# A change to a kernel

A Trainium2 kernel in raw Bass. Each change is traced through the code before it is run; then its result is given, and at the end why.

## The inputs

From the reference program:

~~~python
D_MODEL = 1024
BATCH = 1
SEQ = 256
DEPTH = 2
HEAD_DIM = 64
ROT_DIM = HEAD_DIM // 4
ROPE_THETA = 500000.0
NORM_EPS = 1e-6
NEG_INF = -1e30
MOBA_HEADS = 8
MOBA_BLOCK = 256
MOBA_TOPK = 3
MOBA_Q_CHUNK = 32
NSA_HEADS = 8
NSA_KV_HEADS = 2
NSA_GROUP = NSA_HEADS // NSA_KV_HEADS
NSA_CMP_LEN = 32
NSA_CMP_STRIDE = 16
NSA_CMP_HIDDEN = 256
NSA_SEL_BLOCK = 64
NSA_SEL_TOPK = 16
NSA_WINDOW = 512
NSA_Q_CHUNK = 32
NSA_FORCE = 1e4
DIFF_HEADS = 8
DIFF_QK_DIM = HEAD_DIM
DIFF_V_DIM = 2 * HEAD_DIM
DIFF_Q_CHUNK = 128
FFN_HIDDEN = -(-8 * D_MODEL // (3 * 256)) * 256
MOBA_W = MOBA_HEADS * HEAD_DIM
NSA_Q_W = NSA_HEADS * HEAD_DIM
NSA_KV_W = 3 * 2 * NSA_KV_HEADS * HEAD_DIM
NSA_GATE_W = 3 * NSA_HEADS
SPARSE_IN = 3 * MOBA_W + NSA_Q_W + NSA_KV_W + NSA_GATE_W
SPARSE_SPLITS = [MOBA_W, 2 * MOBA_W, 3 * MOBA_W, 3 * MOBA_W + NSA_Q_W, 3 * MOBA_W + NSA_Q_W + NSA_KV_W]
SPARSE_OUT = MOBA_W + NSA_Q_W
DIFF_OUT = DIFF_HEADS * DIFF_V_DIM
GRID_W = 64
CTX_LEN = 256
def setup_inputs(seed=0):
    out = dict(first_inputs(seed))
    for name, value in second_inputs(seed + 1).items():
        if name != "x":
            out[name + "_2"] = value
    return out
def setup_inputs(seed=0):
    import zlib
    import numpy as np
    out = dict(_drawn_inputs(seed))
    spreads = {}
    factors = {'attn_norm': 4.057,
     'moba_q_norm': 8.0,
     'moba_k_norm': 8.0,
     'nsa_q_norm': 8.0,
     'nsa_k_norm': 8.0,
     'nsa_cmp_pos': 7.296,
     'diff_q_norm': 8.0,
     'diff_k_norm': 8.0,
     'diff_out_norm': 5.885,
     'ctx_2': 4.216,
     'norm_g_2': 4.592,
     'pool_scale_2': 8.0,
     'attn_q_g_2': 28.529,
     'attn_k_g_2': 27.093,
     'final_g_2': 8.243}
    for name, (base, spread) in spreads.items():
        noise = np.random.default_rng([zlib.crc32(name.encode()), seed]).standard_normal(out[name].shape)
        drawn = base * np.exp(spread * noise) if base else spread * noise
        out[name] = __import__('jax').numpy.asarray(drawn.astype(out[name].dtype))
    for name, factor in factors.items():
        out[name] = (out[name] * factor).astype(out[name].dtype)
    return out
~~~

## The kernel

This version passes the check below. Parts that the changes do not touch are left out, as marked.

~~~python
from contextlib import ExitStack
import numpy as np
import concourse.bass as bass
from concourse import mybir
F32 = mybir.dt.float32
F32R = mybir.dt.float32r
BF16 = mybir.dt.bfloat16
I32 = mybir.dt.int32
ALU = mybir.AluOpType
ACT = mybir.ActivationFunctionType
AX = mybir.AxisListType.X
P = 128
D = 1024
S = 256
TT = S // P
# ... lines 16 to 18 left out
HD = 64
HD2 = 128
SP_IN = 2840
NCMP = 15
# ... lines 23 to 78 left out
def build(nc, x, c, positions, ada_w, ada_b, attn_norm, ffn_norm, ffn_w_gate, ffn_w_up, ffn_w_down,
# ... lines 80 to 85 left out
    with stack:
# ... lines 87 to 89 left out
        def sem(name):
            if name not in sems:
                sems[name] = stack.enter_context(nc.semaphore(name))
            return sems[name]
# ... lines 94 to 102 left out
        ring = sb("ring", [P, 2, 2048])
        modrow = sb("modrow", [P, 6, 256])
# ... lines 105 to 123 left out
        stat = sb("stat", [P, 64])
# ... lines 125 to 143 left out
        def wk(a, n):
            return work[:, a:a + n]
        ident = const("ident")
        D_BANKS = (4, 5, 6, 2)
        ADA_BANK = 7
        H_BANKS = (2, 0, 1, 3)
        HIDDEN_BANKS = (0, 2, 4)
        TO_ROWS, TO_HIDDEN = (6, 0, 1, 3), (6, 3, 2, 4)
# ... lines 152 to 161 stand in the diff
        final_g = wk(8192, D)
        r0 = wk(0, TT * SP_IN).rearrange("p (t n) -> p t n", t=TT)
        kd0 = wk(5680, 2048).rearrange("p (t y g n) -> p t y g n", t=TT, y=4, g=2)
        qt0 = wk(7728, 5120).rearrange("p (r n) -> p r n", r=20)
        blk = wk(12848, 1024).rearrange("p (s k n) -> p s k n", s=2, k=16)
        cmp_s = wk(5680, 256).rearrange("p (t h n) -> p t h n", t=TT, h=8)
        cmp_T = wk(5936, 256).rearrange("p (t n) -> p t n", t=TT)
        hidr = work[0:64, 6192:6448]
        hidT = wk(6448, 128).rearrange("p (k n) -> p k n", k=2)
        vbd = wk(6576, 512)
        r1 = wk(0, TT * 3072).rearrange("p (t n) -> p t n", t=TT)
        qt1 = wk(6144, 4096).rearrange("p (r n) -> p r n", r=16)
        kvc = wk(0, 2048).rearrange("p (t n) -> p t n", t=TT)
        kvl = wk(2048, 2048).rearrange("p (t n) -> p t n", t=TT)
# ... lines 176 to 181 left out
        def seg(name, kind, srcs, count, width=1024):
# ... lines 183 to 199 left out
        for s_ in range(2):
# ... lines 201 to 214 left out
        def unit_source(s_, i):
            kind = s_["kind"]
# ... lines 217 to 230 left out
        CMP_RAW = by_name["out0"]["base"]
# ... lines 232 to 242 left out
        for s_ in segs:
# ... lines 244 to 249 left out
        for s_ in segs:
            if s_["kind"] in ("pair", "up"):
# ... lines 252 to 256 left out
        VECTORS = 24
        RING_UNITS = 4 * VECTORS
        adaw = [ada_w[0], ada_w[1], ada_w_2[0], ada_w_2[1]]
        adab = [ada_b[0:1], ada_b[1:2], ada_b_2[0:1], ada_b_2[1:2]]
        w1c = nsa_cmp_w1[0].rearrange("s l d e -> s (l d) e").rearrange("s (k p) e -> s p k e", p=P)
        def ring_at(g, j):
# ... lines 263 to 296 stand in the diff
        for kind_ in PANEL_KIND:
            act_count.append(act_count[-1] + (2 if kind_ == "rows" else 0))
            dve_count.append(dve_count[-1] + (2 if kind_ == "rows" else 4))
        PANEL_SEGS = ["in0_2", "in0_0", "in0_1", "out0", "down0", "in1_0", "in1_1", "in1_2", "out1", "down1",
                      "pool0", "down20", "pool1", "down21", "kvc", "q3", "kvl", "out3", "down3"]
        panel_end = [by_name[n_]["base"] + by_name[n_]["count"] for n_ in PANEL_SEGS]
        gate_psum, gate_copied = sem("gate_psum"), sem("gate_copied")
        NORMS = [(0, 0, 0), (0, 0, 1), (0, 1, 0), (0, 1, 1), (0, 2, 0), (0, 2, 1), (1, 2, 0), (1, 2, 1),
                 (1, 3, 0), (0, 3, 0), (0, 3, 1)]
        RESIDUALS_BEFORE = [0, 1, 2, 3, 4, 5, 6, 7, 8, 8, 9, 10]
        GATES = [(0, 0, 0), (0, 0, 1), (1, 0, 0), (1, 0, 1), (2, 0, 0), (2, 0, 1), (2, 1, 0), (2, 1, 1), (3, 0, 0), (3, 0, 1)]
# ... lines 308 to 310 left out
        T_BANKS = [TO_HIDDEN if n in (1, 3, 5, 7, 10) else TO_ROWS for n in range(len(NORMS))]
        PLAIN = (4, 6)
        def q_groups(stage):
            if stage == 0:
                def src(r, t):
# ... lines 316 to 328 left out
            k = [([src[:, t, h * P:(h + 1) * P] for src in (kvc, kvl) for t in range(TT)], kt3[:, h, :]) for h in range(4)]
# ... lines 330 to 332 left out
        def att(stage):
# ... lines 334 to 337 left out
            a.taken, a.mixed = sem(f"a{stage}_taken"), sem(f"a{stage}_mixed")
            a.steps = {0: 12, 1: 8, 3: 8}[stage]
# ... lines 340 to 346 stand in the diff
            if stage == 1:
                a.mix = wk(base, 2 * a.width).rearrange("p (b m n) -> p b m n", b=2, m=1)
                base += 2 * a.width
            a.pt = wk(base, 2 * a.maps * a.width).rearrange("p (b m n) -> p b m n", b=2, m=a.maps)
            a.scale = float(HD2 if stage == 3 else HD) ** -0.5
            return a
        ATT = {n: att(n) for n in (0, 1, 3)}
# ... lines 354 to 378 left out
        def _(sp):
# ... lines 380 to 392 left out
            def weight_dma(s_, i):
                u = s_["base"] + i
                before = raw_at(u) - 4
                if before >= CMP_RAW + 4:
                    sp.wait_ge(lo_ready, 2 * (before - 4 + 1))
                elif before >= CMP_RAW:
                    sp.wait_ge(cmp_used, (before - CMP_RAW) // 2 + 1)
                elif before >= 0:
                    sp.wait_ge(lo_ready, 2 * (before + 1))
                dst = raw_view(u)[:, 0:unit_width(s_)].rearrange("p (k n) -> p k n", k=unit_split(s_))
                sp.dma_start(dst, unit_source(s_, i)).then_inc(raw_landed(u)[0], 16)
            def compression_dma(j):
                before = CMP_RAW + j - 4
                sp.wait_ge(lo_ready, 2 * (before + 1))
                slot = (CMP_RAW + j) % 4
                dst = wraw[:, slot, :].rearrange("p (k e) -> p k e", k=8)
                sp.dma_start(dst, w1c[j % 2][:, (j // 2) * 8:(j // 2 + 1) * 8, :]).then_inc(raw_full[slot], 16)
            sp.wait_ge(ring_used, 4)
# ... lines 411 to 433 left out
            sp.dma_start(final_g, final_g_2.rearrange("(a n) -> a n", a=1).to_broadcast([P, D])).then_inc(sem("final_landed"), 16)
# ... lines 435 to 441 left out
        def _(act):
# ... lines 443 to 445 left out
            step_no = [0]
# ... lines 447 to 449 left out
            def link(ins):
                chained[0] += 1
                ins.then_inc(chain, 1)
                act.wait_ge(chain, chained[0])
            def ring_fill(upto):
                while ring_next[0] < min(upto, RING_UNITS):
                    ring_dma(act, ring_next[0])
# ... lines 457 to 469 stand in the diff
                if u >= 2:
                    act.wait_ge(unit_done, u - 1)
                if s_["kind"] == "down":
# ... lines 473 to 499 left out
            def stream(name, hold_last=False):
# ... lines 501 to 507 stand in the diff
                    if s_["kind"] != "down":
# ... lines 509 to 516 stand in the diff
                act.wait_ge(dve_emptied, dve_count[panel + 1])
                for v, q in zip(views, squares_of(views, sq)):
                    nc.scalar.activation(q, v, ACT.Square).then_inc(head_squares, 1)
            def row_segment(name, hold_last=True, ada=False, heads=None, beside=None, own=False):
                s_ = by_name[name]
                for i in range(s_["count"]):
                    if ada:
                        ada_step()
                    if not (hold_last and i == s_["count"] - 1) and not (own and i >= s_["count"] - 2):
                        split_unit(s_["base"] + i + 2)
                    if i == 0 and heads is not None:
                        square_heads(*heads)
                    if beside is not None:
                        beside(i)
# ... lines 531 to 540 left out
            def norm_rows():
                n = norm_no[0]
                norm_no[0] += 1
                strm = NORMS[n][0] if n < len(NORMS) else 0
# ... lines 545 to 555 left out
            def norm_columns():
                n = norm_no[0] - 1
                strm, l, f = NORMS[n]
                for b in (1, 3):
# ... lines 560 to 562 left out
                    for k in (2 * b, 2 * b + 1):
                        shift = 0.0 if n in PLAIN else modT[:, l, strm, f, 0, k:k + 1]
                        ins = nc.scalar.activation(full[:, k, :], ps[:, T_BANKS[n][b], (k % 2) * S:(k % 2 + 1) * S], ACT.Identity,
                                                   bias=shift, scale=modA[:, l, strm, f, k:k + 1])
# ... lines 567 to 587 left out
            def attention(stage, beside=None):
                a = ATT[stage]
                def exps(i):
# ... lines 591 to 596 left out
                    for m in range(2):
# ... lines 598 to 602 left out
                        for lo, hi, r in spans:
                            col = 4 * i + 2 * m + r if stage != 3 else 2 * i + m
                            bias = rowmax[:, i % 2, 2 * m + r:2 * m + r + 1] if stage != 3 else rowmax[:, i % 2, m:m + 1]
# ... lines 606 to 608 left out
                def copy_pt(i):
# ... lines 610 to 612 left out
                    if stage == 1:
                        src = ps[:, 4 + i % 2, 0:a.width]
                        dst = a.pt[:, i % 2, 0, :]
                    else:
                        src = ps[:, 4:6, 0:a.width]
                        dst = a.pt[:, i % 2, :, :]
                    nc.scalar.activation(dst, src, ACT.Copy).then_inc(a.pT, 1)
# ... lines 620 to 658 left out
            def doubled_keys(i):
                if i == 1:
                    nc.scalar.activation(gsig[:, :, :], r0[:, :, 2816:2840], ACT.Exp, scale=-1.0).then_inc(sem("gsig_exp"), 1)
                if i == 2:
                    act.wait_ge(sem("key_heads0"), 1)
                    for t in range(TT):
                        for y, col, w in ((0, 2048, 4), (2, 2304, 2), (3, 2560, 2)):
                            src = r0[:, t, col:col + w * HD].rearrange("p (g d) -> p g d", d=HD)
                            dst = kd0[:, t, :, :, :].rearrange("p y g n -> p (y g) n")[:, 2 * y:2 * y + w, :].rearrange("p g (u d) -> p g u d", u=2)
# ... lines 668 to 689 left out
            attention(0, beside=compression)
            out_turn(0)
            row_segment("out0", ada=True)
            next_panel()
            norm(spread_gate=True)
            bias(1)
            held_split("out0")
            stream("up0")
            stream("down0", hold_last=True)
            next_panel()
# ... lines 700 to 706 stand in the diff
            act.wait_ge(sem("lam_sum"), 1)
            nc.scalar.activation(lam_s[:, 2:4], lam_s[:, 0:2], ACT.Exp).then_inc(sem("lam_exp"), 1)
            gate()
# ... lines 710 to 716 stand in the diff
            held_split("out1")
            stream("up1")
            stream("down1", hold_last=True)
            next_panel()
            for s_ in range(2):
                act.wait_ge(unit_done, panel_end[9 if s_ == 0 else 11])
                act.dma_start(wk(0, 2048), pool_mats).then_inc(sem("pool_landed"), 16)
                act.dma_start(wk(2048, D), pool_scale_2[0:1].to_broadcast([P, D])).then_inc(sem("pool_landed"), 16)
# ... lines 725 to 760 stand in the diff
            stream("up3")
            stream("down3")
# ... lines 763 to 765 left out
        def _(dve):
            chained = [0]
            chain = sem("dve_chain")
            step_no = [0]
# ... lines 770 to 772 left out
            def link(ins):
                chained[0] += 1
                ins.then_inc(chain, 1)
                dve.wait_ge(chain, chained[0])
            def vector_out(g):
# ... lines 778 to 793 stand in the diff
                    src = ps[:, ADA_BANK, :].rearrange("p (w q j r) -> p w q j r", w=2, q=2, r=32)[:, :, :, :, strm]
                    for w in range(2):
                        dst = modT[:, l, strm, f, w, :].rearrange("p (j q) -> p q j", q=2)
                        ins = nc.vector.tensor_copy(dst, src[:, w])
                link(ins)
                g = 16 * f + 8 * l if l < 2 else 32 + (l - 2) * 16 + 8 * f
                for strm in range(2 if l >= 2 else 1):
                    ins = nc.vector.scalar_tensor_tensor(out=modA[:, l, strm, f, :], in0=modT[:, l, strm, f, 1, :], scalar=1.0,
                                                         in1=paramT[:, g:g + 8], op0=ALU.add, op1=ALU.mult)
                ins.then_inc(mod_ready, 1)
                dve.wait_ge(mod_ready, 2 * l + f + 1)
# ... lines 805 to 820 left out
            def hidden_out(s_, i):
# ... lines 822 to 826 left out
                pair = s_["kind"] == "pair"
                n = i // 2 if pair else i
                dve.wait_ge(unit_done, u + 1)
                if pair and i % 2:
                    dst = hid[:, 512 * n:512 * n + 512]
                else:
                    dve.wait_ge(hid_done, hb + n - 1)
                    dst = hbuf[:, n % 2, :]
                nc.vector.tensor_reduce(dst.rearrange("p (f n) -> p f n", f=2), hidden_banks(i), AX, ALU.add).then_inc(hid_sum, 1)
                if pair and i % 2:
# ... lines 837 to 853 stand in the diff
                    if ada:
                        ada_step()
                    if not (hold_last and i == s_["count"] - 1) and not (own and i >= s_["count"] - 2):
                        split_unit(s_["base"] + i + 2)
                    if heads is not None:
                        heads(i)
# ... lines 860 to 868 left out
            def residual(strm):
# ... lines 870 to 877 left out
                else:
                    dve.wait_ge(gate_copied, 2 * sum(1 for g in GATES[:e + 1] if not (g[0] == 2 and g[2] == 0)))
# ... lines 880 to 882 left out
                for t in range(TT):
                    for h in range(2):
# ... lines 885 to 891 left out
                        nc.vector.tensor_tensor(res[:, strm, t, cols], res[:, strm, t, cols], tmp[:, t, cols], ALU.add).then_inc(sem("res_ready"), 1)
# ... lines 893 to 902 left out
            def norm_rows():
                n = norm_no[0]
                norm_no[0] += 1
                strm = NORMS[n][0] if n < len(NORMS) else 0
# ... lines 907 to 912 left out
                if n < len(NORMS):
                    for h in range(2):
                        for t in range(TT):
                            cols = slice(512 * h, 512 * h + 512)
                            nc.vector.tensor_scalar(xn[:, t, cols], res[:, strm, t, cols], rstat[:, t:t + 1], None, ALU.mult).then_inc(sem("xn_ready"), 1)
            def norm_columns():
                n = norm_no[0] - 1
                strm, l, f = NORMS[n]
                if n in PLAIN:
                    s_ = (n - 4) // 2
                    dve.wait_ge(sem("pool_landed"), 32 * (s_ + 1))
                    for h in range(2):
                        dve.wait_ge(gate_psum, 2 * (4 + 2 * s_) + h + 1)
                        nc.vector.tensor_tensor(gate_b[:, 512 * h:512 * h + 512], ps[:, D_BANKS[h], :], wk(2048 + 512 * h, 512), ALU.mult).then_inc(sem("pool_gate"), 1)
                def modulated(k):
                    src = ps[:, T_BANKS[n][k // 2], (k % 2) * S:(k % 2 + 1) * S]
# ... lines 929 to 996 left out
            def attention(stage, beside=None):
# ... lines 998 to 1025 left out
                def take(i):
                    dve.wait_ge(a.pv, i + 1)
                    if stage == 0:
# ... lines 1029 to 1033 left out
                        dst = r0[:, :, cols:cols + 2 * HD].rearrange("p t (m d) -> p m t d", m=2)
                        cf3 = cf.rearrange("p (m t c) -> p m t c", m=2, t=TT)
                        if i < 4:
                            for m in range(2):
                                ins = nc.vector.tensor_tensor(dst[:, m], o[:, m], cf3[:, m].to_broadcast([P, TT, HD]), ALU.mult)
                            ins.then_inc(a.taken, 1)
# ... lines 1040 to 1043 left out
                        if y == 1:
                            for m in range(2):
                                ins = nc.vector.tensor_tensor(dst[:, m], o[:, m], cf3[:, m].to_broadcast([P, TT, HD]), ALU.mult)
                            ins.then_inc(a.taken, 1)
                            dve.wait_ge(a.taken, i + 1)
# ... lines 1049 to 1053 left out
                        for m in range(2):
                            ins = nc.vector.tensor_tensor(dst[:, m], dst[:, m], tmp[:, m], ALU.add)
                        ins.then_inc(a.taken, 1)
                        dve.wait_ge(a.taken, i + 1)
                    elif stage == 1:
                        o = r1[:, :, i * P:(i + 1) * P]
                        nc.vector.tensor_copy(o, ps[:, 6, 0:256].rearrange("p (t d) -> p t d", t=TT)).then_inc(a.taken, 1)
                        dve.wait_ge(a.taken, i + 1)
                        o2 = hbuf[:, i % 2, 0:2 * P].rearrange("p (t d) -> p t d", t=TT)
                        link(nc.vector.tensor_tensor(o2, o, o, ALU.mult))
                        nc.vector.tensor_reduce(stat[:, TT * i:TT * i + TT], o2, AX, ALU.add)
                    else:
                        cf = coef[:, i % 2, 0:2]
                        link(nc.vector.reciprocal(cf, rowsum[:, 2 * i:2 * i + 2]))
                        nc.vector.tensor_tensor(q3[:, :, i * P:(i + 1) * P], ps[:, 6, 0:256].rearrange("p (t d) -> p t d", t=TT),
                                                cf.rearrange("p (t c) -> p t c", c=1).to_broadcast([P, TT, P]), ALU.mult).then_inc(a.taken, 1)
                for i in range(a.steps + a.lag + 1):
                    if i < a.steps:
                        maxima(i)
                    if stage == 1 and 1 <= i <= a.steps:
# ... lines 1074 to 1076 left out
                    if i < a.ada:
                        ada_step()
                    if beside is not None:
                        beside(i)
                dve.wait_ge(a.taken, a.steps)
# ... lines 1082 to 1090 left out
            nc.vector.memset(modrow[:, :, :], 0.0).then_inc(sem("modrow_zero"), 1)
# ... lines 1092 to 1154 left out
            for s_ in range(2):
                for half in range(2):
                    lo, hi = 64 * half, 64 * half + 64
                    for g in range(2):
                        src = qt0[lo:hi, 16 + 2 * s_ + g, :].rearrange("p (n k a) -> p k n a", k=8, a=2)
                        for kh in range(2):
                            s_ap = src[:, :, kh:kh + NCMP, half]
                            dst = blk[lo:hi, s_, 8 * kh:8 * kh + 8, g * NCMP:(g + 1) * NCMP]
# ... lines 1163 to 1227 left out
            columns(0, 1)
            norm()
            held_split("out0")
            stream("up0")
            columns(1, 0)
            stream("down0", hold_last=True)
            residual(0)
            norm()
            held_split("down0")
            rot1 = [wk(10240 + 1024 * t, 1024) for t in range(TT)]
            def heads1(n, i):
                views = head_norm(1, n, (i,))
# ... lines 1240 to 1246 stand in the diff
                if n:
                    heads1(n - 1, 3)
# ... lines 1249 to 1251 left out
            nc.vector.tensor_reduce(lam_s[:, 0:2], lt, AX, ALU.add).then_inc(sem("lam_sum"), 1)
            dve.wait_ge(sem("lam_exp"), 1)
            link(nc.vector.tensor_tensor(lam_s[:, 4:5], lam_s[:, 2:3], lam_s[:, 3:4], ALU.subtract))
            link(nc.vector.tensor_scalar(lam_s[:, 4:5], lam_s[:, 4:5], LAM_INIT, None, ALU.add))
            link(nc.vector.tensor_scalar(gain_o[:, :], gain_o[:, :], 1.0 - LAM_INIT, None, ALU.mult))
            nc.vector.memset(mark[:, 1:2], 0.0).then_inc(sem("heads1"), 1)
# ... lines 1258 to 1264 stand in the diff
            for h in range(ATT[1].steps):
                for t in range(TT):
                    o = r1[:, t, h * P:(h + 1) * P]
                    ins = nc.vector.scalar_tensor_tensor(out=o, in0=o, scalar=rstat[:, TT * h + t:TT * h + t + 1], in1=gain_o[:, :], op0=ALU.mult, op1=ALU.mult)
# ... lines 1269 to 1297 stand in the diff
            acos = [const("ax_cos").rearrange("p (t a b d) -> p t a b d", t=TT, a=1, b=2)[:, t] for t in range(TT)]
            asin = [const("ax_sin").rearrange("p (t a b d) -> p t a b d", t=TT, a=1, b=2)[:, t] for t in range(TT)]
            rot3 = [wk(8192 + 2048 * t, 2048) for t in range(TT)]
            def heads3(n, parts):
                views = head_norm(3, n, parts)
                if n > 0 and 3 in parts:
                    nh = views[0].shape[2]
                    rows = q3 if n == 1 else kvl
# ... lines 1306 to 1311 stand in the diff
                    held_split(name)
# ... lines 1313 to 1324 stand in the diff
            stream("up3")
            stream("down3")
# ... lines 1327 to 1335 left out
        def _(pe):
            mm = nc.tensor.matmul
            step_no = [0]
# ... lines 1339 to 1353 left out
            def vector_unit(g, j):
                r = ring_at(g, j)
                if j == 0:
                    if g > 0:
                        pe.wait_ge(mod_rows, g)
                    bank7_wait()
                ring_wait(pe, r)
                for kk in range(2):
                    kt = 2 * j + kk
                    for c_ in range(4):
                        ins = mm(ps[32 * c_:32 * c_ + 32, ADA_BANK, 0:256], cpad[:, 0 if g < 12 else 1, kt, :],
                                 ring_view(r)[:, kk * D + 256 * c_:kk * D + 256 * (c_ + 1)], start=(kt == 0), stop=(kt == KT - 1))
# ... lines 1366 to 1375 stand in the diff
                for w in range(2):
                    for q in range(2):
                        ins = nc.tensor.transpose(ps[:, ADA_BANK, (2 * w + q) * P:(2 * w + q + 1) * P], modrow[:, 3 * f + w, q * P:(q + 1) * P], ident)
                ins.then_inc(ada_turn, 1)
                bank7[0] = (mod_ready, 2 * l + f + 1)
# ... lines 1381 to 1383 left out
            def three(dst, s_hi, s_lo, m_hi, m_lo, start, stop, skip=False):
                mm(dst, s_hi, m_hi, start=start, stop=False, skip_group_check=skip)
                mm(dst, s_hi, m_lo, start=False, stop=False, skip_group_check=skip)
                return mm(dst, s_lo, m_hi, start=False, stop=stop, skip_group_check=skip)
            def emptied(n, t):
                if n == 0:
                    return
                if gate_out[0] is not None:
                    pe.wait_ge(*gate_out[0])
                if t == 0:
                    if act_count[n]:
                        pe.wait_ge(act_emptied, act_count[n])
                    if PANEL_KIND[n - 1] == "res":
# ... lines 1397 to 1403 stand in the diff
                w = s_["width"]
                for i in range(4):
# ... lines 1406 to 1411 stand in the diff
                        if t == 0 and h == 0:
                            fed_wait(k)
                            unit_wait(u, kk)
                        if k == 0 and h == 0:
                            emptied(n, t)
                        wd = min(512, w - 512 * h)
                        c0 = kk * w + 512 * h
                        ins = three(ps[:, D_BANKS[2 * t + h], 0:wd], hT_hi[:, k, t * P:(t + 1) * P], hT_lo[:, k, t * P:(t + 1) * P],
                                    whi[:, u % 2, c0:c0 + wd], wlo[:, u % 2, c0:c0 + wd], k == 0, k == KT - 1)
                        if k == KT - 1 and res_kind and (t, h) != (1, 1):
                            ins.then_inc(quarter_done, 1)
                        if k == KT - 1 and not res_kind and (t, h) == (0, 1):
                            ins.then_inc(tile0_done, 1)
                    ins.then_inc(unit_done, 1)
                fed[0] = None
            def hidden_unit(s_, i):
# ... lines 1428 to 1440 left out
                    mm(ps[:, bank, :], whi[:, u % 2, c0:c0 + P], hT[:, :, k, :], start=(k == 0), stop=False, skip_group_check=True)
                    ins = mm(ps[:, bank, 0:S], wlo[:, u % 2, c0:c0 + P], hT_hi[:, k, :], start=False, stop=(k == KT - 1), skip_group_check=True)
# ... lines 1443 to 1455 stand in the diff
                for t in range(TT):
                    emptied(n0, t)
                tag = s_["name"][4:]
                pe.wait_ge(hid_sum, sum_base[tag] + by_name["up" + tag]["count"] - 1)
                for q in range(4):
                    mm(ps[:, D_BANKS[q], :], zero16[0:1, 0:P], zero16[0:1, :], start=True, stop=False, skip_group_check=True)
                def unit(i):
                    u = s_["base"] + i
                    last = i == s_["count"] - 1
                    for t, h, kk in BY_QUARTER if last else BY_K:
                        if t == 0 and h == 0:
                            unit_wait(u, kk)
                        c0 = kk * 1024 + 512 * h
                        a0 = kk * S + t * P
                        ins = three(ps[:, D_BANKS[2 * t + h], :], act_hi[:, u % 2, a0:a0 + P], act_lo[:, u % 2, a0:a0 + P],
                                    whi[:, u % 2, c0:c0 + 512], wlo[:, u % 2, c0:c0 + 512], False, False, True)
# ... lines 1472 to 1482 stand in the diff
                strm = NORMS[n][0]
                if n in PLAIN:
                    pe.wait_ge(sem("pool_landed"), 32 * (1 if n == 4 else 2))
                mats = wk(0, 2048).rearrange("p (g j n) -> p g j n", g=4, j=TT)
                idle_products(IDLE_BANK, IDLE_NORM.get(n, 0))
                for b in range(4):
                    if b % 2 == 0:
                        pe.wait_ge(sem("xn_ready"), 4 * n + 2 + b)
                    if b == 3 and T_BANKS[n] is TO_HIDDEN:
# ... lines 1492 to 1504 left out
            def gate():
                l, strm, f = GATES[gate_no[0]]
# ... lines 1507 to 1523 left out
                if pooled:
                    gate_out[0] = (sem("pool_gate"), 2 * strm + 2)
                else:
                    gate_out[0] = (gate_copied, 2 * sum(1 for g in GATES[:e + 1] if not (g[0] == 2 and g[2] == 0)))
            def turns(stage, first=0, last=None):
                groups = q_groups(stage)
                last = len(groups) if last is None else last
# ... lines 1531 to 1544 left out
            def attention(stage, beside=None):
# ... lines 1546 to 1592 left out
                def values(i):
                    pe.wait_ge(a.pT, i + 1)
                    if i >= 1:
                        pe.wait_ge(a.taken, i)
# ... lines 1597 to 1624 left out
                pe.wait_ge(a.taken, a.steps)
# ... lines 1626 to 1708 left out
            attention(0, beside=compression)
            pe.wait_ge(sem("cmp_taken"), 2)
            out_turn(0)
            row_segment("out0", ada=True)
            columns(0, 1, 6)
# ... lines 1714 to 1741 stand in the diff
                n = panel_no[0]
                panel_no[0] += 1
                unit_wait(u, 1)
                for t in range(TT):
                    emptied(n, t)
                    for g in range(4):
# ... lines 1748 to 1752 left out
                                        whi[:, u % 2, k * 256:(k + 1) * 256], wlo[:, u % 2, k * 256:(k + 1) * 256], kk == 0, kk == 1)
# ... lines 1754 to 1779 stand in the diff
            down_segment("down3")
# ... lines 1781 to 1785 left out
def kernel(**inputs):
# ... lines 1787 to 1793 left out
    for name, a in [(n, _np.ascontiguousarray(inputs[n])) for n in _INS] + [("consts", consts), ("pool_mats", pool_mats)]:
        arrays[f"in_{name}_dram"] = a
        args.append(nc.dram_tensor(f"in_{name}_dram", a.shape, _mybir.dt.from_np(a.dtype), kind="ExternalInput").ap())
    args.append(nc.dram_tensor("out_0_dram", (1, S, D), F32, kind="ExternalOutput").ap())
# ... lines 1798 to 1800 left out
~~~

## The check

Each version is built for the chip and then run in the instruction-level simulator with its race detector on. The run must end, and the outputs must be finite and agree with the reference within bounds. A version can fail by a data race, a semaphore race, a deadlock, NaN or inf, wrong values, a read of memory that it has not written, or a refusal by the build. The simulator fills memory that was never written with NaN and refuses most reads of bytes that still belong to an earlier tile.

## Change 1, to the kernel above

~~~diff
--- before.py
+++ after.py
@@ -152,10 +152,10 @@
         TURN_BANKS = (0, 1, 3, 2)
         LINK_BANK = 7
         IDLE_BANK = 0
-        IDLE_NORM = {1: 7, 2: 24, 3: 7, 4: 4, 5: 3, 6: 4, 7: 3, 8: 24, 9: 14, 10: 5}
-        IDLE_GATE = {1: 5, 2: 12, 3: 6, 4: 16, 5: 10, 6: 9, 7: 10, 8: 8, 9: 6}
-        IDLE_HEADS = {1: 5, 3: 62}
-        IDLE_ROWS = 10
+        IDLE_NORM = {1: 7, 2: 6, 4: 2, 8: 6, 9: 2, 10: 5}
+        IDLE_GATE = {1: 5, 2: 6, 4: 4, 9: 6}
+        IDLE_HEADS = {1: 5, 3: 46}
+        IDLE_ROWS = 4
         xn = wk(12288, 2048).rearrange("p (t n) -> p t n", t=TT)
         full = wk(14336, 2048).rearrange("p (k n) -> p k n", k=KT)
         hid = wk(0, 8192)
@@ -263,34 +263,47 @@
             return 4 * g + j
         def ring_unit(r):
             return r // 4, r % 4
-        STEP_PLAN = [0, 1, 2, 3, 4, 5, 9, 10, 11, 21, 22, 23]
-        STREAM_PLAN = {"up0": (6, 3), "up1": (12, 5), "down1": (17, 1), "up21": (18, 3)}
+        STEP_PLAN = [(g, j) for g in range(6) for j in range(4)] + [(9, 2), (9, 3)] + [(10, j) for j in range(4)] + [(11, 0), (11, 1)]
+        STREAM_PLAN = {"up0": (6, 2, 0), "up1": (13, 3, 2), "down1": (16, 1, 0)}
+        BESIDE_FILL = {"down0": (2, 36), "down1": (5, 72), "up20": (2, 80), "up21": (2, 88), "up1": (0, 54)}
+        FOUR_SLOTS = (8, 12, 17, 18, 19, 20, 21, 22)
         EARLY = range(2, 8)
         ring_full = [sem("ring_full0"), sem("ring_full1")]
         early_full = {r: sem(f"early_full{r}") for r in EARLY}
         ring_used = sem("ring_used")
         mod_rows, ada_turn, mod_ready, bias_landed = sem("mod_rows"), sem("ada_turn"), sem("mod_ready"), sem("bias_landed")
+        x_full = [sem("x_full0"), sem("x_full1")]
+        ring_slot, slot_use, slot_before = [], [], []
+        last_use = {}
+        for r in range(RING_UNITS):
+            g, j = r // 4, r % 4
+            slot = ("early", r) if r in EARLY else ("x", j - 2) if g in FOUR_SLOTS and j >= 2 else ("ring", r % 2)
+            ring_slot.append(slot)
+            slot_before.append(last_use.get(slot, -1))
+            slot_use.append(sum(1 for s_ in ring_slot if s_ == slot))
+            last_use[slot] = r
         def ring_view(r):
-            return wk((r - EARLY.start) * 2048, 2048) if r in EARLY else ring[:, r % 2, :]
+            kind, n = ring_slot[r]
+            if kind == "early":
+                return wk((r - EARLY.start) * 2048, 2048)
+            return wk(8192 + 2048 * n, 2048) if kind == "x" else ring[:, n, :]
+        def ring_landed(r):
+            kind, n = ring_slot[r]
+            return {"early": early_full, "x": x_full, "ring": ring_full}[kind][n], 16 * slot_use[r]
         def ring_dma(eng, r):
             if r >= RING_UNITS:
                 return
             a, b = ring_unit(r)
-            if r >= EARLY.stop:
-                before = r - 1 - (len(EARLY) if r < EARLY.stop + 2 else 0)
-                eng.wait_ge(ring_used, before)
+            if slot_before[r] >= 0:
+                eng.wait_ge(ring_used, slot_before[r] + 1)
             dst = ring_view(r)
             l, v = a // 6, a % 6
             at = v * D
             src = adaw[l][2 * b * P:(2 * b + 2) * P, :].rearrange("(k p) n -> p k n", p=P)[:, :, at:at + D]
             dst = dst.rearrange("p (k n) -> p k n", k=2)
-            eng.dma_start(dst, src).then_inc(early_full[r] if r in EARLY else ring_full[r % 2], 16)
+            eng.dma_start(dst, src).then_inc(ring_landed(r)[0], 16)
         def ring_wait(eng, r):
-            if r in EARLY:
-                eng.wait_ge(early_full[r], 16)
-                return
-            landed = 16 * (r // 2 + 1 - (len(EARLY) // 2 if r >= EARLY.stop else 0))
-            eng.wait_ge(ring_full[r % 2], landed)
+            eng.wait_ge(*ring_landed(r))
         PANEL_KIND = ["rows"] * 3 + ["res", "res"] + ["rows"] * 3 + ["res", "res"] + ["res"] * 4 + ["rows"] * 3 + ["res", "res"]
         act_emptied, dve_emptied = sem("act_emptied"), sem("dve_emptied")
         act_count, dve_count = [0], [0]
@@ -340,7 +353,7 @@
             a.width = 512 if stage == 3 else 384
             a.maps = 1 if stage == 1 else 2
             a.lag = 2 if stage == 1 else 1
-            a.ada = {0: 0, 1: 8, 3: 8}[stage]
+            a.ada = {0: 0, 1: 8, 3: 0}[stage]
             base = {0: 12848, 1: 10240, 3: 10240}[stage]
             a.p = wk(base, 4 * a.width).rearrange("p (b m n) -> p b m n", b=2, m=2)
             base += 4 * a.width
@@ -457,13 +470,16 @@
                     ring_next[0] += 1
             def ada_step(n=1):
                 for _ in range(n):
-                    q, j = step_no[0] // 4, step_no[0] % 4
+                    g, j = STEP_PLAN[step_no[0]]
                     step_no[0] += 1
-                    if q < len(STEP_PLAN):
-                        ring_fill(ring_at(STEP_PLAN[q], j) + 3)
+                    ring_fill(ring_at(g, j) + 3)
             def bias(l):
                 for strm in range(2 if l >= 2 else 1):
                     act.dma_start(modrow[strm:P:32, :, :], adab[l].rearrange("a (v j n) -> (a j) v n", v=6, j=4)).then_inc(bias_landed, 16)
+            def bias_last(slots):
+                for strm in range(2):
+                    for v in slots:
+                        act.dma_start(modrow[strm:P:32, v, :], adab[3][:, v * D:(v + 1) * D].rearrange("a (j n) -> (a j) n", j=4)).then_inc(bias_landed, 16)
             def split_weights(s_, i):
                 u = s_["base"] + i
                 act.wait_ge(*raw_landed(u))
@@ -501,7 +517,8 @@
                 s_ = by_name[name]
                 if s_["kind"] == "down":
                     act.wait_ge(hid_done, hid_base[name[4:]] + s_["count"])
-                first, many = STREAM_PLAN.get(name, (0, 0))
+                first, many, off = STREAM_PLAN.get(name, (0, 0, 0))
+                fill_at, fill_to = BESIDE_FILL.get(name, (-1, 0))
                 for i in range(s_["count"]):
                     if i < s_["count"] - 2:
                         split_unit(s_["base"] + i + 2)
@@ -509,8 +526,10 @@
                         hidden_out(s_, i)
                     if i == s_["count"] - 2 or i == s_["count"] - 1 and not hold_last:
                         split_unit(s_["base"] + i + 2)
-                    if i < 4 * many:
-                        ring_fill(ring_at(first + i // 4, i % 4) + 3)
+                    if 0 <= i - off < 4 * many:
+                        ring_fill(ring_at(first, i - off) + 3)
+                    if i == fill_at:
+                        ring_fill(fill_to)
             def square_heads(layer, n):
                 views, _, sq, _, panel = heads_of(layer, n)
                 act.wait_ge(act_emptied, act_count[panel + 1])
@@ -700,7 +719,7 @@
             norm()
             held_split("down0")
             for n in range(3):
-                row_segment(f"in1_{n}", heads=(1, n - 1) if n else None)
+                row_segment(f"in1_{n}", heads=(1, n - 1) if n else None, beside=(lambda i: ring_fill(38) if i == 1 else None) if n == 0 else None)
                 panel_rows(r1, 1024 * n, 1024)
                 next_panel()
                 held_split(f"in1_{n}")
@@ -710,7 +729,11 @@
             turns(1)
             attention(1)
             out_turn(1)
-            row_segment("out1", ada=True)
+            def next_vector(i):
+                if i == 1:
+                    act.wait_ge(ATT[1].taken, ATT[1].steps)
+                    ring_fill(52)
+            row_segment("out1", beside=next_vector)
             next_panel()
             norm(spread_gate=True)
             bias(2)
@@ -725,36 +748,40 @@
                 norm()
                 if s_ == 0:
                     held_split("down1")
+                    ring_fill(76)
+                    bias_last((0, 1, 3, 4))
                 else:
                     held_split("down20")
+                    ring_fill(84)
                 gate_no[0] += 1
                 next_panel()
                 norm(spread_gate=True)
                 split_unit(by_name[f"pool{s_}"]["base"] + 2)
                 if s_ == 1:
-                    bias(3)
+                    bias_last((2, 5))
                 stream(f"up2{s_}")
                 stream(f"down2{s_}", hold_last=True)
                 next_panel()
             norm()
             held_split("down21")
-            row_segment("kvc")
+            row_segment("kvc", beside=lambda i: ring_fill(92) if i == 1 else None)
             panel_rows(kvc, 0, 1024)
             next_panel()
             norm()
             held_split("kvc")
             for n, (name, rows) in enumerate((("q3", q3), ("kvl", kvl))):
-                row_segment(name, heads=(3, n))
+                row_segment(name, heads=(3, n), beside=(lambda i: ring_fill(94) if i == 1 else None) if n == 0 else None)
                 panel_rows(rows, 0, 1024)
                 next_panel()
                 if name == "kvl":
                     square_heads(3, 2)
                 held_split(name)
+            ring_fill(96)
             gate()
             turns(3)
             attention(3)
             out_turn(3)
-            row_segment("out3", ada=True)
+            row_segment("out3")
             next_panel()
             norm(spread_gate=True)
             held_split("out3")
@@ -778,16 +805,18 @@
                 l, v = g // 6, g % 6
                 dve.wait_ge(ring_used, ring_at(g, 3) + 1)
                 if v == 0:
-                    dve.wait_ge(bias_landed, (16, 32, 64, 96)[l])
+                    dve.wait_ge(bias_landed, (16, 32, 64, 192)[l])
+                if g == 20:
+                    dve.wait_ge(bias_landed, 256)
                 at = v * 256
                 m = modrow[:, :, :].rearrange("p v n -> p (v n)")[:, at:at + 256]
                 nc.vector.tensor_tensor(m, ps[:, ADA_BANK, 0:256], m, ALU.add).then_inc(mod_rows, 1)
             def ada_step(n=1):
                 for _ in range(n):
-                    q, j = step_no[0] // 4, step_no[0] % 4
+                    g, j = STEP_PLAN[step_no[0]]
                     step_no[0] += 1
-                    if q < len(STEP_PLAN) and j == 3:
-                        vector_out(STEP_PLAN[q])
+                    if j == 3:
+                        vector_out(g)
             def columns(l, f):
                 dve.wait_ge(ada_turn, 2 * l + f + 1)
                 for strm in range(2 if l >= 2 else 1):
@@ -837,17 +866,19 @@
                     dve.wait_ge(hact_done, hb + n + 1)
                     dve.wait_ge(hid_sum, sb_ + i + 1)
                     nc.vector.tensor_tensor(dst, dst, hbuf[:, n % 2, :], ALU.mult).then_inc(hid_done, 1)
-            def stream(name, hold_last=False):
+            def stream(name, hold_last=False, beside=None):
                 s_ = by_name[name]
-                first, many = STREAM_PLAN.get(name, (0, 0))
+                first, many, off = STREAM_PLAN.get(name, (0, 0, 0))
                 for i in range(s_["count"]):
                     if i < s_["count"] - 2:
                         split_unit(s_["base"] + i + 2)
                     hidden_out(s_, i)
                     if i == s_["count"] - 2 or i == s_["count"] - 1 and not hold_last:
                         split_unit(s_["base"] + i + 2)
-                    if i < 4 * many and i % 4 == 3:
-                        vector_out(first + i // 4)
+                    if 0 <= i - off < 4 * many and (i - off) % 4 == 3:
+                        vector_out(first + (i - off) // 4)
+                    if beside is not None:
+                        beside(i)
             def row_segment(name, hold_last=True, ada=False, heads=None, own=False):
                 s_ = by_name[name]
                 for i in range(s_["count"]):
@@ -1240,7 +1271,7 @@
                 if i == 3:
                     rotate([v[:, :, :, 0:16] for v in views], cosv, sinv, [z[:, 0:512] for z in rot1], 8)
             for n in range(3):
-                row_segment(f"in1_{n}", heads=(lambda i: heads1(n - 1, i) if i < 3 else None) if n else None)
+                row_segment(f"in1_{n}", heads=(lambda i: heads1(n - 1, i) if i < 3 else None) if n else (lambda i: vector_out(8) if i == 0 else None))
                 panel_rows(r1, 1024 * n, 1024)
                 if n < 2:
                     held_split(f"in1_{n}")
@@ -1258,7 +1289,6 @@
             held_split("in1_2")
             turns(1)
             attention(1)
-            columns(1, 1)
             n = TT * ATT[1].steps
             link(nc.vector.tensor_scalar(stat[:, 0:n], stat[:, 0:n], 1.0 / HD2, EPS, ALU.mult, ALU.add))
             rsqrt(n)
@@ -1269,29 +1299,34 @@
                 if h % 2 == 1:
                     ins.then_inc(sem("rows1"), 1)
             out_turn(1)
-            row_segment("out1", ada=True)
+            def second_norm(i):
+                if i == 0:
+                    vector_out(11)
+                if i == 2:
+                    columns(1, 1)
+            row_segment("out1", heads=second_norm)
             residual(0)
             norm()
             held_split("out1")
-            stream("up1")
+            stream("up1", beside=lambda i: vector_out(12) if i == 1 else None)
             columns(2, 0)
-            stream("down1", hold_last=True)
-            columns(2, 1)
+            stream("down1", hold_last=True, beside=lambda i: columns(2, 1) if i == 6 else None)
             residual(0)
             for s_ in range(2):
                 norm()
                 held_split("down1" if s_ == 0 else "down20")
+                vector_out(17 if s_ == 0 else 19)
                 residual(s_)
                 norm()
                 split_unit(by_name[f"pool{s_}"]["base"] + 2)
-                stream(f"up2{s_}")
+                stream(f"up2{s_}", beside=lambda i: vector_out(18 if s_ == 0 else 20) if i == 1 else None)
                 if s_ == 1:
                     columns(3, 0)
                 stream(f"down2{s_}", hold_last=True)
                 residual(s_)
             norm()
             held_split("down21")
-            row_segment("kvc")
+            row_segment("kvc", heads=lambda i: vector_out(21) if i == 0 else None)
             panel_rows(kvc, 0, 1024)
             norm()
             held_split("kvc")
@@ -1306,6 +1341,8 @@
                     rv = [rows[:, t, 0:nh * P].rearrange("p (a b d) -> p a b d", a=nh, b=2) for t in range(TT)]
                     rotate(rv, acos, asin, [z[:, 0:nh * 256] for z in rot3], 32)
             for n, (name, rows) in enumerate((("q3", q3), ("kvl", kvl))):
+                if n == 0:
+                    vector_out(22)
                 row_segment(name, heads=lambda i: heads3(n, range(i, min(i + 1, 3))))
                 panel_rows(rows, 0, 1024)
                 if name == "q3":
@@ -1313,12 +1350,13 @@
                 heads3(n, (3,))
             heads3(2, range(4))
             nc.vector.memset(mark[:, 1:2], 0.0).then_inc(sem("heads3"), 1)
+            vector_out(23)
             held_split("kvl")
             turns(3)
             attention(3)
             columns(3, 1)
             out_turn(3)
-            row_segment("out3", ada=True)
+            row_segment("out3")
             residual(0)
             norm()
             held_split("out3")
@@ -1366,10 +1404,9 @@
                 ins.then_inc(ring_used, 1)
             def ada_step(n=1):
                 for _ in range(n):
-                    q, j = step_no[0] // 4, step_no[0] % 4
+                    g, j = STEP_PLAN[step_no[0]]
                     step_no[0] += 1
-                    if q < len(STEP_PLAN):
-                        vector_unit(STEP_PLAN[q], j)
+                    vector_unit(g, j)
             def columns(l, f, done):
                 pe.wait_ge(mod_rows, done)
                 bank7_wait()
@@ -1397,7 +1434,10 @@
                         pe.wait_ge(dve_emptied, dve_count[n])
                 elif dve_count[n]:
                     pe.wait_ge(dve_emptied, dve_count[n])
-            def row_segment(name, ada=False):
+            def vector_units(g, first, last):
+                for j in range(first, last):
+                    vector_unit(g, j)
+            def row_segment(name, ada=False, beside=None):
                 s_ = by_name[name]
                 n = panel_no[0]
                 panel_no[0] += 1
@@ -1406,6 +1446,8 @@
                     u = s_["base"] + i
                     if ada:
                         ada_step()
+                    if beside is not None:
+                        beside(i)
                     res_kind = PANEL_KIND[n] == "res"
                     for t, h, kk in BY_TILE if i == 0 or i == 3 and not res_kind else BY_QUARTER if i == 3 else BY_K:
                         k = 2 * i + kk
@@ -1443,13 +1485,13 @@
                 ins.then_inc(unit_done, 1)
             def up_segment(name):
                 s_ = by_name[name]
-                first, many = STREAM_PLAN.get(name, (0, 0))
+                first, many, off = STREAM_PLAN.get(name, (0, 0, 0))
                 for i in range(s_["count"]):
                     hidden_unit(s_, i)
-                    if i < 4 * many:
-                        vector_unit(first + i // 4, i % 4)
+                    if 0 <= i - off < 4 * many:
+                        vector_unit(first + (i - off) // 4, (i - off) % 4)
                 fed[0] = None
-            def down_segment(name):
+            def down_segment(name, beside=None):
                 s_ = by_name[name]
                 n0 = panel_no[0]
                 panel_no[0] += 1
@@ -1472,11 +1514,13 @@
                         if last and kk == 1 and (t, h) != (1, 1):
                             ins.then_inc(quarter_done, 1)
                     ins.then_inc(unit_done, 1)
-                first, many = STREAM_PLAN.get(name, (0, 0))
+                first, many, off = STREAM_PLAN.get(name, (0, 0, 0))
                 for i in range(s_["count"]):
                     unit(i)
-                    if i < 4 * many:
-                        vector_unit(first + i // 4, i % 4)
+                    if 0 <= i - off < 4 * many:
+                        vector_unit(first + (i - off) // 4, (i - off) % 4)
+                    if beside is not None:
+                        beside(i)
             def norm():
                 n = norm_no[0]
                 norm_no[0] += 1
@@ -1714,28 +1758,34 @@
             gate()
             norm()
             up_segment("up0")
-            columns(1, 0, 9)
+            columns(1, 0, 8)
             down_segment("down0")
+            vector_units(8, 0, 4)
             norm()
             for n in range(3):
                 row_segment(f"in1_{n}")
+            vector_units(9, 0, 2)
             gate()
             idle_products(IDLE_BANK, IDLE_HEADS[1])
             pe.wait_ge(sem("heads1"), 1)
             turns(1)
             turned(1)
             attention(1)
-            columns(1, 1, 11)
+            vector_units(11, 2, 4)
             out_turn(1)
-            row_segment("out1", ada=True)
+            row_segment("out1", beside=lambda i: columns(1, 1, 12) if i == 2 else None)
+            vector_units(12, 0, 2)
             gate()
+            vector_units(12, 2, 4)
             norm()
             up_segment("up1")
-            columns(2, 0, 17)
-            down_segment("down1")
-            columns(2, 1, 18)
+            columns(2, 0, 16)
+            down_segment("down1", beside=lambda i: columns(2, 1, 17) if i == 5 else None)
             for strm in range(2):
+                pooled_vector, hidden_vector = (17, 18) if strm == 0 else (19, 20)
+                vector_units(pooled_vector, 0, 4 if strm == 0 else 3)
                 gate()
+                vector_units(pooled_vector, 4 if strm == 0 else 3, 4)
                 norm()
                 s_ = by_name[f"pool{strm}"]
                 u = s_["base"]
@@ -1754,26 +1804,32 @@
                         if (t, g) in ((0, 1), (0, 3), (1, 1)):
                             ins.then_inc(quarter_done, 1)
                 ins.then_inc(unit_done, 1)
+                vector_units(hidden_vector, 0, 3)
                 gate()
+                vector_units(hidden_vector, 3, 4)
                 norm()
                 up_segment(f"up2{strm}")
                 if strm == 1:
                     columns(3, 0, 21)
                 down_segment(f"down2{strm}")
+            vector_units(21, 0, 4)
             norm()
             row_segment("kvc")
+            vector_units(22, 0, 4)
             norm()
             row_segment("q3")
             row_segment("kvl")
+            vector_units(23, 0, 2)
             gate()
+            vector_units(23, 2, 4)
             idle_products(IDLE_BANK, IDLE_HEADS[3])
             pe.wait_ge(sem("heads3"), 1)
             turns(3)
             turned(3)
             attention(3)
-            columns(3, 1, 23)
+            columns(3, 1, 24)
             out_turn(3)
-            row_segment("out3", ada=True)
+            row_segment("out3")
             gate()
             norm()
             up_segment("up3")
~~~

### Trace

1. The diff, hunk by hunk.
 - IDLE_* constants: fewer idle products on PE bank 0.
 - STEP_PLAN becomes (g, j) pairs; STREAM_PLAN gains an offset; BESIDE_FILL, FOUR_SLOTS and x_full are new. Units j>=2 of groups 8, 12, 17–22 land in work[8192:12288].
 - a.ada for stage 3 goes 8 to 0.
 - ACT: ada_step, bias_last, stream fills, row_segment beside fills.
 - DVE: vector_out waits on bias_landed, ada_step, stream beside, explicit vector_out calls, columns(1,1) and (2,1) moved.
 - PE: vector_units, beside hooks, columns counts 8, 12, 16, 17, 21, 24.

2. Order of groups on PE. STEP_PLAN holds 24+2+4+2 = 32 pairs. Before attention 1 the old plan used entries 0–5 (24 steps) with up0 taking 6–8. The new up0 takes 6, 7. Then vector_units(8, 0, 4), (9, 0, 2); attention 1 takes 8 steps: (9,2),(9,3),(10,0..3),(11,0),(11,1); then (11,2..4), (12,0..2), (12,2..4). up1 takes 13, 14, 15, down1 takes 16, then 17, 18 (strm 0), 19, 20 (strm 1), 21, 22, 23. Each of 24 groups appears once and in order, so ring_used counts r+1 after unit r. Steps before attention 1 must total 24: the old `ada_step(8)` and row_segment calls used entries 0..5, the same 24.

3. DVE order. vector_out: 0–5 by steps, 6, 7 in up0, 8 at in1_0 i=0. Attention 1 on DVE runs 8 ada_steps: j==3 at (9,3) gives 9 and (10,3) gives 10. Then 11 and 12 beside, 13–15, 16, 17, 18, 19, 20, 21, 22, 23. mod_rows reaches g+1 in order. PE vector_unit(g, 0) waits mod_rows >= g.

4. Slots. For r=32..35 (g=8): 32, 33 go to ring 0 and 1, 34, 35 to x 0 and 1. r=36: ring 0, before = 32, waits ring_used >= 33. EARLY r=2..7; r=8 ring 0 has before 0, r=9 before 1. Increment targets 16*slot_use match per slot, with at most one DMA in flight per slot, since the next fill waits for the use of the former. ring_wait's count is thus exact.

5. Fill ranges on ACT. stream up0: ring_fill(ring_at(6, i)+3), up to 24+7+3 = 34. At that call r=32 (before 30, ring_used 31) and r=33 are legal: PE uses unit 31 at i=7 of up0. The fill of r=33 waits ring_used >= 32, issued at i=7, after hidden unit 7 on PE. Then BESIDE_FILL down0 (2, 36) fills r=34, 35 into work[8192:12288] at i=2 of down0. Does hid = wk(0, 8192) leave it free? Yes. xn is at 12288. What else lies in 8192–12288 before, among others: qt0 at 7728–12848; a.p of stage 0 starts only at 12848. Those are dead before up0, since the turns ended and attention 0 finished. xbuf r=34's slot_before is -1, so no ring wait; but ACT reached down0 i=2, whose stream waits hid_done for the whole of up0, which follows PE's attention 0. The race needs ordering from PE's qt0 reads to ACT: ACT split units wait unit_done (PE in order). Closed. EARLY r=2..7 occupy work[0:12288] at the start, used by PE before r0 writes; x slots overlap early 6, 7 and ordering again by PE chain.

6. Who rewrites 8192–12288 after g=8, among others? r1 is wk(0, 6144), qt1 is 6144–10240, rot1 is 10240–12288. Units 34, 35 are read by PE in vector_units(8, 0, 4) before norm. rot1 is written by DVE in heads1, in in1_1; DVE's vector_out(8) waits ring_used 36 in in1_0. qt1 is written after turns by DVE or ACT, after PE. Closed for these.

7. in1_0 ACT: ring_fill(38) at i=1: r=36, 37 wait ring_used 33, 34; PE passed those before norm. Attention 1 steps: (9,2) fill to 41: r=38 before 36, r=39 before 37, r=40 before 38 waits ring_used 39, which PE does in step (9,2). In the passing pattern ring_at+3 also fills unit r+2, waiting for unit r. So ACT waits on PE's ada_step within the same step index, as before. Last (11,1) = r 45, fills to 48: r=47, after r=46 at (11,0). Then vector_units(11, 2, 4) uses 46, 47. r=48, 49 wait 47, 48; 50, 51 are x slots.

8. next_vector at out1 i=1: waits a.taken >= 8, fills to 52: 50, 51 into work[8192:12288]. That overlaps qt1 (to 10240) and stage-1 a.p at 10240. With width 384: a.p is 10240–11776, a.mix 11776–12544, a.pt 12544–13312. All are read by PE (qt1 in logits, pt in values) or DVE mix. a.taken 8 comes after PV of step 7, so PE reads are complete. ACT exps on a.p precede DVE's mix, which waits for `a.exps` before a.taken reaches 8. DVE's reads and writes of a.mix precede take. Yet DVE mean-square o2 uses hbuf, not work. Closed. DVE after a.taken: scaling writes r1 (0–3072). out_turn reads r1.

9. Does ACT's out1 i=1 fill deadlock? r=48 waits ring_used 47; PE does 46 after attention. PE uses 46 and 47 before out_turn. Fine. PE (12, 0) follows out1 and waits mod_rows 12, from vector_out(11) at DVE out1 i=0, which waits ring_used 48. PE columns(1,1,12) at out1 i=2, before unit 2: waits mod_rows 12. DVE at i=0 splits unit base+2 then vector_out(11): no dependency on PE's later units. DVE i=1 splits unit 3, waiting hi_ready, before which ACT waits unit_done for unit 1: done before PE's i=2. DVE i=2: no split for own; columns waits ada_turn. PE unit 2 waits splits done earlier. Closed. Bank 7: columns(1,1) calls bank7_wait, whose prior is mod_ready or so; vector_unit(12,0) then waits bank7 mod_ready 4. DVE gives it at i=2 of out1, independent.

10. Bank 7 as LINK_BANK and quarter usage: turned, attention banks 0–6. LINK_BANK 7 is used in omitted lines. A vector in flight over bank 7 across `gate()` is the question: PE runs vector_units(9, 0, 2), then gate, turns(1), turned(1), attention with steps (9,2). Group 9 is half accumulated in ADA_BANK while gate, turns(1) and turned run. If gate or turned writes bank 7, the partial sum dies. The printed lines put gate products in D_BANKS (4, 5, 6, 2), turns in banks 0, 1, 3, 2, and idle products in bank 0, so none of those reach bank 7. `LINK_BANK = 7` is used only in lines left out, as is the body of `turned`, so this one rests open. Group 12 (2+2), 19 (3+1), 18 and 20 (3+1) and 23 (2+2) straddle only gate(), which is clear by the D_BANKS evidence.

11. modrow for layer 3. bias(2) brings bias_landed to 64 (16+16+32). `bias_last((0, 1, 3, 4))` is 8 DMAs, +128 = 192; `bias_last((2, 5))` is 4, +64 = 256. Both waits match. Can the second batch meet the wait for 192? It is issued in s_=1 after `unit_done >= panel_end[11]` (down20), while DVE's g=18 wait stands in up20 at i=1, whose hidden results feed down20. No. Are slots 0, 1, 3, 4 still needed by layer 2? columns(2,0) and (2,1) transpose them on PE before the end of down1, and ACT has waited panel_end[9]. Slot 5 receives group 17 later and is read by gate (2, ., 1); slots 2 and 5 are reloaded at the place where bias(3) reloaded everything.

12. Gates read slots 2 and 5. Gate (1,0,0) needs group 8: vector_units(9, 0, 2) has waited mod_rows 9. Gate (1,0,1) needs 11: (12, 0) waited 12. Gate (2,0,1) needs 17: (18, 0) waited 18. Gate (3,0,0) needs 20: (23, 0) waited 23. Gate (3,0,1) needs 23: columns(3, 1, 24). All closed.

13. up1 with offset 2. BESIDE_FILL (0, 54) fills 52, 53 (ring_used 49, 50, done before norm). At i=2, ring_fill(55) needs ring_used 53, unit (13, 0), which PE runs after hidden unit 2; that waits mod_rows 13 from DVE's vector_out(12) at i=1. No circle. Last trip is i=13. down1: DVE vector_out(16) at i=3, PE columns(2,1,17) at i=5, DVE columns at i=6 after split of unit 8. PE unit 5 needs nothing later, so that closes.

14. Pooled layers. r=70, 71 fill at down1 i=5 (slot before 50, 51, ring_used 51, 52). ring_fill(76) after norm: 74, 75 wait 71, 72, given by PE before that norm. up20 fills 76–79, ring_fill(84) 80–83, up21 84–87, each waiting units that PE used before the preceding norm. pool_mats and pool_scale lie in work[0:3072], hid in [0:8192], xn from 12288; the x slots stay clear. PE (20, 0) needs mod_rows 20 from vector_out(19), which DVE issues after its norm and with no need of PE's later work.

15. Last stretch. kvc i=1 fills 88–91 (waits 85–88, done by vector_units(21, 0, 4) before norm). rot3 = wk(8192...12288) overlaps x slots of r=90, 91: DVE calls vector_out(22), waiting ring_used 92, before q3, so rot3 follows PE's reads. ring_fill(96) waits 93 and 94, from PE (23, 0..1), which precede PE's gate and need r=92, 93 filled at q3. DVE's vector_out(23) waits 96 after the heads3 mark, and PE does (23, 2..3) before waiting heads3. final_g shares 8192; it is issued for the end of the program, after group 22.

16. Step totals. Old calls gave 12*4 = 48 steps: 24 early, 8 attention 1, 4 out1, 8 attention 3, 4 out3. Removing out1, out3 and attention 3 leaves 32 = len(STEP_PLAN), so the unguarded index does not overrun. Reduced idle products write nothing that is read.

17. Forecast: no circle, count error or unordered reuse is established. The riskiest access is the DMA of r=50, 51 over qt1 and attention 1's buffers, closed by `act.wait_ge(ATT[1].taken, ATT[1].steps)`. The residue of doubt is bank 7 between (9, 1) and (9, 2), and scratch placed in left-out lines. A pass is expected.

Verdict before the run: it passes the check (chance of passing: 77 in 100).

### Result

The version failed with a data race.

~~~text
RaceCondition: Single-core race (core 0)
READ(stat) without proper synchronization with prior op WRITE(stat) which is DVE instruction #736, but this READ is only synchronized with DVE instructions through #735.
Prior Instruction I-3945 : DVE TensorReduce wait:S[dve_chain]>=256 out=[dt.float32@stat_set+14:[[64, 128], [1, 2]]] in=[dt.float32@hbuf_set+512:[[1024, 128], [128, 2], [1, 128]]] op=AluOpType.add axis=AxisListType.X 
Current Instruction I-3947 : DVE TensorScalarPtr wait:S[a1_taken]>=8 out=[dt.float32@stat_set:[[64, 128], [1, 16]]] in=[dt.float32@stat_set:[[64, 128], [1, 16]], 0.0078125, 0.000001] op0=AluOpType.mult reverse0=False op1=AluOpType.add reverse1=False apply_transpose=False is_tensor_scalar_addr=False is_scalar_tensor_tensor=False is_tensor_tensor_scan=False negate_second_output=False  update:S[dve_chain]++1
~~~

## Trying a fix

The prior instruction is the `tensor_reduce` of `take(7)` in stage 1. Its output `stat_set+14`, two elements, is `TT * i` for `i` = 7, and its `dve_chain>=256` belongs to the preceding linked square. The current one is the `tensor_scalar` over the 16 entries of `stat[:, 0:n]`, waiting only for `a1_taken>=8`. That count comes from the PSUM copy issued before the square and the reduce, so DVE is ordered through #735, not #736. The reduce has no increment. Before the change, `columns(1, 1)` stood between them, and its `link` and `mod_ready` waits covered the reduce; moving it into `second_norm` removed them. The repair needs a wait or an explicit drain that covers the reduce. Linking it at its source keeps the move of `columns`. The printed place where `columns(2, 1)` moved shows no such unsignalled result read next.

~~~diff
--- before.py
+++ after.py
@@ -1093,5 +1093,5 @@
                         o2 = hbuf[:, i % 2, 0:2 * P].rearrange("p (t d) -> p t d", t=TT)
                         link(nc.vector.tensor_tensor(o2, o, o, ALU.mult))
-                        nc.vector.tensor_reduce(stat[:, TT * i:TT * i + TT], o2, AX, ALU.add)
+                        link(nc.vector.tensor_reduce(stat[:, TT * i:TT * i + TT], o2, AX, ALU.add))
                     else:
                         cf = coef[:, i % 2, 0:2]
~~~

Each reduce now raises `dve_chain`, and DVE waits for it before going on, so the read of all 16 `stat` entries is ordered after the last write. `link` counts its own increments, so later chain waits shift together, and the new wait needs no other engine. It takes no space. The remaining risk is a later fault that this stop hid: bank 7 around `gate` and `turned`, the shared slots at 8192, or the layer 3 bias order. Chance of passing: 77 in 100.

The patched version passed the check.

The pass confirms that the missing completion wait was the fault and that the trace's other doubts hid no second failure; the patched version was not run on a chip. The patch cures the fault and keeps the move. It orders more than needed at steps 0 to 6, where the next square's `link` already covered the reduce; one wait after step 7 would do. "so DVE is ordered through #735" is misattributed: the square's chain wait gives that, not the copy's count.

## Why change 1 failed

A DVE read must be synchronised with the DVE write before it; program order on the engine is not enough. The `link` and `mod_ready` waits inside `columns(1, 1)`, which stood after `attention(1)`, were on later DVE operations than the reduce and so protected it.

A chip is likely harmed (not run). The Trainium skill's page "VectorE: DVE Perf Modes" says the DRAIN makes no same-engine read-after-write safe, and reports a tail just written read stale; a semaphore or one intervening DVE operation removes it. The printed lines show no DVE compute between these two.

The trace in hindsight. The fault lies in what step 9 did not check. Step 1 lists "columns(1,1) and (2,1) moved", and step 9 follows `columns(1,1)` only to its new place in `second_norm`. It never asks what its old place gave the operations after `attention(1)`. Step 8 comes nearest: "Yet DVE mean-square o2 uses hbuf, not work. Closed." It looks at the scratch buffer and not at the reduce's destination `stat`, which the very next context lines read. The printed code sufficed.

The other counts rechecked (32 steps, `bias_landed` 64, 192, 256, and the ring waits) hold, and the patched version passes with them unchanged. Step 17's "no circle, count error or unordered reuse is established" was too wide: the steps on buffer reuse set one engine or a DMA against another, not DVE against itself. Its riskiest access and its residue of doubt were misplaced too, since the fault stands in printed lines.

Two slips had no part in the failure. Step 9's "DVE i=2: no split for own" is false: `own` defaults to False and `row_segment("out1", heads=second_norm)` does not pass it, so DVE calls `split_unit` for the unit at base + 4 there, before `columns(1, 1)`. Step 8's "scaling writes r1 (0–3072)" is wrong as well: with two tiles 3072 apart it writes work[0:1024] and work[3072:4096], still clear of the x slots.

To carry over. When a change moves a call away from between two operations of one engine, list the semaphore waits and instructions inside that call. Then check whether a result written before its old place is now read after that place with no wait left that covers the write.
